# A change to a kernel

A Trainium2 kernel in raw Bass. Each change is traced through the code before it is run; then its result is given, and at the end why.

## The inputs

From the reference program:

~~~python
D_MODEL = 1024
BATCH = 1
SEQ = 512
DEPTH = 1
CHUNK = 64
CONV_WIDTH = 512
CONV_KERNEL = 31
RWKV_WIDTH = 512
RWKV_HEAD = 64
RWKV_HEADS = RWKV_WIDTH // RWKV_HEAD
LORA_W = 64
LORA_A = 64
LORA_G = 128
N_EXPERTS = 64
TOP_K = 8
N_GROUPS = 8
TOPK_GROUPS = 4
D_EXPERT = 256
D_SHARED = 256
ROUTED_SCALE = 2.5
EXPERT_BLOCK = 256
RMS_EPS = 1e-6
LN_EPS = 1e-5
GN_EPS = 64e-5
COL_CONV = 2 * CONV_WIDTH
COL_RWKV = 3 * RWKV_WIDTH + LORA_W + LORA_A + LORA_G
COL_GATE = 2 * D_MODEL
D_IN = COL_CONV + COL_RWKV + COL_GATE
kernel_name = 'hybrid_conv_rwkv7_moe_stream_encoder'
_drawn_inputs = setup_inputs
def setup_inputs(seed: int = 0) -> dict:
    key = jax.random.key(seed)
    keys = jax.random.split(key, 40)
    counter = [0]
    def nk():
        k = keys[counter[0]]
        counter[0] += 1
        return k
    def nrm(shape, scale):
        return jax.random.normal(nk(), shape, jnp.float32) * scale
    def gain(shape):
        return 1.0 + nrm(shape, 0.05)
    L, D, CW, RW = DEPTH, D_MODEL, CONV_WIDTH, RWKV_WIDTH
    return {
        'x': nrm((BATCH, SEQ, D), 1.0),
        'c': nrm((BATCH, D), 1.0),
        'w_ada': nrm((L, D, 6 * D), 0.5 * D ** -0.5),
        'b_ada': nrm((L, 6 * D), 0.02),
        'norm_mix_pre': gain((L, D)),
        'norm_mix_post': gain((L, D)),
        'norm_ffn_pre': gain((L, D)),
        'norm_ffn_post': gain((L, D)),
        'w_in': nrm((L, D, D_IN), D ** -0.5),
        'mu_shift': jax.random.uniform(nk(), (L, COL_RWKV), jnp.float32),
        'conv_w': nrm((L, CONV_KERNEL, CW), CONV_KERNEL ** -0.5),
        'conv_b': nrm((L, CW), 0.02),
        'conv_ln_g': gain((L, CW)),
        'conv_ln_b': nrm((L, CW), 0.02),
        'p_conv': nrm((L, CW, D), CW ** -0.5),
        'w0': nrm((L, RW), 1.0) - 1.5,
        'w2': nrm((L, LORA_W, RW), LORA_W ** -0.5),
        'a0': nrm((L, RW), 0.5),
        'a2': nrm((L, LORA_A, RW), 0.5 * LORA_A ** -0.5),
        'g2': nrm((L, LORA_G, RW), LORA_G ** -0.5),
        'k_k': 0.85 + nrm((L, RW), 0.05),
        'k_a': gain((L, RW)),
        'r_k': nrm((L, RWKV_HEADS, RWKV_HEAD), 0.1),
        'gn_g': gain((L, RW)),
        'gn_b': nrm((L, RW), 0.02),
        'p_rwkv': nrm((L, RW, D), RW ** -0.5),
        'w_o': nrm((L, D, D), D ** -0.5),
        'w_router': nrm((L, D, N_EXPERTS), D ** -0.5),
        'b_router': nrm((L, N_EXPERTS), 0.01),
        'we_gate': nrm((L, N_EXPERTS, D, D_EXPERT), D ** -0.5),
        'we_up': nrm((L, N_EXPERTS, D, D_EXPERT), D ** -0.5),
        'we_down': nrm((L, N_EXPERTS, D_EXPERT, D), D_EXPERT ** -0.5),
        'ws_gate': nrm((L, D, D_SHARED), D ** -0.5),
        'ws_up': nrm((L, D, D_SHARED), D ** -0.5),
        'ws_down': nrm((L, D_SHARED, D), D_SHARED ** -0.5),
    }
def setup_inputs(seed=0):
    import zlib
    import numpy as np
    out = dict(_drawn_inputs(seed))
    spreads = {}
    factors = {'norm_ffn_post': 4.123, 'conv_b': 2.874, 'conv_ln_b': 3.646, 'k_k': 3.247, 'gn_b': 5.184}
    for name, (base, spread) in spreads.items():
        noise = np.random.default_rng([zlib.crc32(name.encode()), seed]).standard_normal(out[name].shape)
        drawn = base * np.exp(spread * noise) if base else spread * noise
        out[name] = __import__('jax').numpy.asarray(drawn.astype(out[name].dtype))
    for name, factor in factors.items():
        out[name] = (out[name] * factor).astype(out[name].dtype)
    return out
~~~

## The kernel

This version passes the check below. Parts that the changes do not touch are left out, as marked.

~~~python
from contextlib import ExitStack
import concourse.bass as bass
from concourse import mybir
F32 = mybir.dt.float32
F32R = mybir.dt.float32r
BF16 = mybir.dt.bfloat16
I32 = mybir.dt.int32
U32 = mybir.dt.uint32
ALU = mybir.AluOpType
ACT = mybir.ActivationFunctionType
AX = mybir.AxisListType
P = 128
D = 1024
S = 512
KD = D // P
NT = S // P
# ... lines 17 to 24 left out
COL_GATE = 2 * D
NE, NG, PER, TOPK, TOPG = 64, 8, 8, 8, 4
# ... lines 27 to 30 left out
N = 512
class Link:
    def __init__(self, engine, semaphore):
        self.engine, self.semaphore, self.count = engine, semaphore, 0
    def sign(self, instruction):
        self.count += 1
        instruction.then_inc(self.semaphore, 1)
        return self.count
    def wait(self, count=None):
        self.engine.wait_ge(self.semaphore, self.count if count is None else count)
# ... lines 41 to 43 left out
class Memory:
    def __init__(self, nc, stack):
        self.nc, self.stack, self.semaphores = nc, stack, []
    def sb(self, name, shape, dtype=F32):
        return self.stack.enter_context(self.nc.sbuf_tensor(name, shape, dtype))
    def bank(self, name, shape=None):
        return self.stack.enter_context(self.nc.psum_tensor(name, shape or [P, N], F32))
    def sem(self, name):
        self.semaphores.append(self.nc.alloc_semaphore(name=name))
        return self.semaphores[-1]
    def reset_semaphores(self):
        self.nc.clear_and_free_semaphores(self.semaphores)
        self.nc.all_engine_barrier()
# ... lines 57 to 66 left out
ADA = 6 * D // N
N_WIDE = ADA + 2 * len(GAINS)
IN_SLICES = ([(o, N) for o in range(0, COL_CONV, N)]
             + [(COL_CONV + o, N) for o in range(0, 3 * RW, N)]
             + [(COL_CONV + COL_RWKV + o, N) for o in range(0, COL_GATE, N)]
# ... lines 72 to 94 left out
def mod_part(keep, i):
    return keep.mod[:, i * N:i * N + N] if i < ADA - 2 else keep.gate2[:, (i - ADA + 2) * N:(i - ADA + 3) * N]
def project(nc, w, keep, mix):
    with ExitStack() as stack:
        m = Memory(nc, stack)
        with ExitStack() as first_use:
            mf = Memory(nc, first_use)
            ring = mf.sb("ring1", [P, RING1, KD, N])
            x = mf.sb("x1", [P, NT, D])
            hT = mf.sb("hT", [P, KD, S])
        ring_lo = m.sb("ring_lo", [P, RING1, KD, N], F32R)
# ... lines 106 to 110 left out
        acc = m.sb("ada_acc", [P, 2, N])
# ... lines 112 to 115 left out
        wide = m.sb("wide", [N_WIDE, N])
# ... lines 117 to 125 left out
        s_slot = [m.sem(f"p1_slot{i}_in") for i in range(RING1)]
# ... lines 127 to 145 left out
        def slot_wait(engine, item):
            n = STREAM_AT[item]
            engine.wait_ge(s_slot[n % RING1], 16 * (n // RING1 + 1))
# ... lines 149 to 152 left out
        def free_wait(engine, item):
            kind, i = item
            if kind == "ada":
                engine.wait_ge(s_adam, i + 1)
            else:
                engine.wait_ge(s_z, z_end[i])
# ... lines 159 to 168 left out
        def _(sp):
            sp.dma_start(crow[:, :], w["c"][0].rearrange("(r n) -> r n", n=P)).then_inc(s_crow, 16)
            sp.dma_start(wide[0:ADA, :], w["b_ada"][0].rearrange("(r n) -> r n", n=N)).then_inc(s_wide, 16)
            for g, name in enumerate(GAINS):
                sp.dma_start(wide[ADA + 2 * g:ADA + 2 * g + 2, :],
                              w[name][0].rearrange("(r n) -> r n", n=N)).then_inc(s_wide, 16)
            sp.dma_start(x[:, :, :], w["x"][0].rearrange("(t p) d -> p t d", p=P)).then_inc(s_x, 16)
            for n, (kind, i) in enumerate(STREAM):
                if n >= RING1:
                    free_wait(sp, STREAM[n - RING1])
                if kind == "ada":
                    at, width, source = i * N, N, w["w_ada"][0]
# ... lines 181 to 200 left out
        def _(act):
            link = Link(act, s_a)
            for name, count in VEC_ROWS:
# ... lines 204 to 207 left out
                act.dma_start(vrows[r:r + count, :], src.rearrange("(r n) -> r n", n=P)).then_inc(s_vrows, 16)
# ... lines 209 to 216 left out
            act.activation(mean_sq[:, :], sums[:, :], ACT.Copy, scale=1.0 / D, bias=RMS_EPS).then_inc(s_sq, 1)
# ... lines 218 to 263 left out
        def _(pe):
# ... lines 265 to 290 left out
            def mod_columns(i):
                pe.wait_ge(s_mod, i + 1)
                for j in range(i * N // P, (i + 1) * N // P):
# ... lines 294 to 323 left out
            for n, (s, t) in enumerate(Z_TILES):
# ... lines 325 to 333 left out
                cs = slice(n % 2 * P, n % 2 * P + P)
                for k in range(KD):
# ... lines 336 to 338 left out
                    for i, (weights, h) in enumerate(((w_hi[:, n // 2 % 2, k, cs], h_hi), (w_hi[:, n // 2 % 2, k, cs], h_lo),
                                                      (w_lo[:, k, cs], h_hi))):
# ... lines 341 to 436 left out
def rwkv(nc, w, keep, mix):
    with ExitStack() as stack:
        m = Memory(nc, stack)
# ... lines 440 to 458 left out
        B = 32
# ... lines 460 to 475 left out
        psum = m.bank("all_banks", [P, 8 * N])
# ... lines 477 to 521 left out
        def bank(i):
            return psum[:, i * N:(i + 1) * N]
        def two(i, parts=slice(0, P)):
            return psum[parts, i * N:(i + 2) * N].rearrange("p (h t) -> p h t", h=HEADS)
# ... lines 526 to 531 left out
        def span(c):
            return slice(c * P, (c + 1) * P)
        def half(q):
            return slice(HD * q, HD * q + HD)
# ... lines 536 to 539 left out
        BLOCKS32 = ((slice(32, 64), slice(0, 32)), (slice(96, 128), slice(64, 96)))
# ... lines 541 to 588 left out
        def _(act):
# ... lines 590 to 650 left out
            def take_z32(c):
# ... lines 652 to 654 left out
                for rows, cols in BLOCKS32:
                    act.activation(Z[rows, :, cols], two(4, rows)[:, :, cols], ACT.Copy).then_inc(s_z32A, 1)
            def take_x32(c):
                act.wait_ge(s_x32, c + 1)
                for rows, cols in BLOCKS32:
                    act.activation(XS[rows, c, :, cols], two(6, rows)[:, :, cols], ACT.Copy).then_inc(s_x32A, 1)
            def take_xt32(c):
                act.wait_ge(s_xt32, c + 1)
                for cols, rows in BLOCKS32:
                    act.activation(XTS[rows, c, :, cols], two(4, rows)[:, :, cols], ACT.Copy).then_inc(s_xt32A, 1)
            def take_z64(c):
                act.wait_ge(s_z64, c + 1)
                act.activation(Z[HD:P, :, 0:HD], two(6, slice(HD, P))[:, :, 0:HD], ACT.Copy).then_inc(s_z64A, 1)
            def take_xt64(c):
                act.wait_ge(s_xt64, c + 1)
                act.activation(XTS[0:HD, c, :, HD:P], two(4, slice(0, HD))[:, :, HD:P], ACT.Copy).then_inc(s_xt64A, 1)
# ... lines 671 to 674 left out
            def conv_root():
                act.wait_ge(s_cvarV, 1)
                count = link.sign(act.activation(conv_stat[:, :], conv_stat[:, :], ACT.Ln))
                link.wait(count)
# ... lines 679 to 919 left out
        def _(dve):
# ... lines 921 to 987 left out
            for b in range(P // B):
                rows = slice(B * b, B * b + B)
                V.transpose(L32[rows, :, :], every[rows, :, rows].rearrange("p c t -> p t c")).then_inc(s_L32, 1)
# ... lines 991 to 1002 left out
            for j in range(B - 1):
                rows, cols = B - 1 - j, j + 1
                product = rank1[:, 0:rows * cols].rearrange("p (i k) -> p i k", k=cols)
                link(V.tensor_tensor(product, wide(L32[:, j + 1:, j:j + 1], [P, rows, cols]), wide(X32[:, j:j + 1, 0:cols], [P, rows, cols]),
                                     ALU.mult))
                added = V.tensor_tensor(X32[:, j + 1:, 0:cols], X32[:, j + 1:, 0:cols], product, ALU.add)
# ... lines 1009 to 1019 left out
            for b in range(P // B):
                rows = slice(B * b, B * b + B)
                V.transpose(x_out[rows, :, rows].rearrange("p c t -> p t c"),
                            X32[rows, :, :].rearrange("p i k -> p k i")).then_inc(s_X32, 1)
            mask(LAST_C, 0)
            for b in range(P // B):
                rows = slice(B * b, B * b + B)
                V.transpose(xt_out[rows, :, rows].rearrange("p c t -> p t c"), X32[rows, :, :]).then_inc(s_X32, 1)
# ... lines 1028 to 1103 left out
MAXB = NE + S * TOPK // P - 1
NO_TOKEN, NO_ROW = 8 * S, 16 * S * TOPK
BIG = 1e30
def merge_route(nc, w, keep, mix, moe):
    with ExitStack() as stack:
        m = Memory(nc, stack)
# ... lines 1110 to 1137 left out
        before = old(P)
# ... lines 1139 to 1145 left out
        s_pc, s_pr, s_wo, s_x = (m.sem(f"p3_{n}_in") for n in ("p_conv", "p_rwkv", "w_o", "x"))
# ... lines 1147 to 1161 left out
        s_x1, s_xg = m.sem("p3_x1"), m.sem("p3_x1_gained")
# ... lines 1163 to 1178 left out
        def cols(half):
            return slice(half * N, half * N + N)
        @block.sync
        def _(sp):
# ... lines 1183 to 1196 left out
            moe.load_gate_up(sp, 0, 0)
            for t in range(NT):
                sp.wait_ge(s_x1, 2 * t + 2)
                sp.dma_start(keep.x1_dram[t * P:(t + 1) * P, :], x[:, t, :]).then_inc(s_st, 16)
                sp.wait_ge(s_h2, t + 1)
                sp.dma_start(keep.h2_dram[t * P:(t + 1) * P, :], h2[:, t, :]).then_inc(s_st, 16)
            moe.load_gate_up(sp, 1, 1)
            moe.load_gate_up(sp, 2, 2)
            sp.wait_ge(s_done, 1)
            sp.wait_ge(s_wr, 32)
            moe.load_gate_up(sp, 3, 3)
            sp.wait_ge(s_dn, NT)
            for b in range(moe.RING - 1):
                moe.load_down(sp, b, b)
# ... lines 1211 to 1234 left out
        def _(act):
# ... lines 1236 to 1246 left out
            def mean(kind, t):
                link(act.activation(mean_sq[:, kind, t:t + 1], sums[:, kind, t, 0:1], ACT.Identity, bias=sums[:, kind, t, 1:2]))
                act.activation(mean_sq[:, kind, t:t + 1], mean_sq[:, kind, t:t + 1], ACT.Copy, scale=1.0 / D,
                               bias=RMS_EPS).then_inc(s_mean, 1)
            def out_squares(t):
                for half in range(2):
# ... lines 1253 to 1260 left out
                    act.sem_inc(s_osq, 1)
                mean(0, t)
            def x1_squares(t):
                for half in range(2):
                    act.wait_ge(s_x1, 2 * t + half + 1)
                    link(act.activation(stat, x[:, t, cols(half)], ACT.Square, accum_out=sums[:, 1, t, half:half + 1]))
# ... lines 1267 to 1295 left out
            for t in range(NT):
# ... lines 1297 to 1304 left out
                for half in range(2):
                    act.activation(moe.shared[:, t, cols(half)], bank[5 + half][:, :], ACT.Copy).then_inc(s_dnA, 1)
        @block.tensor
        def _(pe):
# ... lines 1309 to 1332 left out
            def out_half(t, half):
                if t >= 2:
                    pe.wait_ge(s_og, 2 * (t - 2) + half + 1)
                for k in range(KD):
                    mm = pe.matmul(bank[(2 * t + half) % 4][:, :], gates[:, k, t * P:(t + 1) * P],
                                   w_o[:, k, cols(half)], start=(k == 0), stop=(k == KD - 1))
# ... lines 1339 to 1364 left out
            def shared_down(t):
# ... lines 1366 to 1376 left out
                for half in range(2):
                    for k in range(2):
                        mm = pe.matmul(bank[5 + half][:, :], hT[:, t % 2, k, :], wsd[:, k, cols(half)],
# ... lines 1380 to 1419 left out
        def _(dve):
# ... lines 1421 to 1458 left out
            link.sign(V.tensor_scalar(tokf[:, 2, :], tokf[:, 0, :], float(TOPK), float(-NO_ROW), ALU.mult, ALU.add))
            dve.wait_ge(s_x, 16)
            gt, g2row, shift = keep.mod[:, 2 * D:3 * D], keep.mod[:, 4 * D:5 * D], keep.mod[:, 3 * D:4 * D]
            def out_gated(t):
                for half in range(2):
                    dve.wait_ge(s_osq, 2 * t + half + 1)
                    V.tensor_tensor(h2[:, t, cols(half)], bank[(2 * t + half) % 4][:, :], gt[:, cols(half)], ALU.mult).then_inc(s_og, 1)
            def x1_made(t):
                dve.wait_ge(s_r, 2 * t + 1)
                for half in range(2):
                    dve.wait_ge(s_og, 2 * t + half + 1)
                    V.scalar_tensor_tensor(out=x[:, t, cols(half)], in0=h2[:, t, cols(half)], scalar=rstd[:, 0, t:t + 1],
                                           in1=x[:, t, cols(half)], op0=ALU.mult, op1=ALU.add).then_inc(s_x1, 1)
            def h2_made(t):
                dve.wait_ge(s_x1, 2 * t + 2)
# ... lines 1474 to 1558 left out
            link(V.tensor_scalar(left, sel, -1.0, 4.0 * S, ALU.add, ALU.mult))
            link.sign(V.tensor_tensor(moe.place[:, :, :], left, bank[7][:, 0:NT * NE].rearrange("p (t e) -> p t e", t=NT), ALU.add))
            link(V.tensor_copy(cnt, bank[7][:, NT * NE:(NT + 1) * NE]))
            link(V.tensor_scalar(more, cnt, float(P), None, ALU.is_gt))
            for j in range(2, NT):
                link(V.tensor_scalar(part, cnt, float(j * P), None, ALU.is_gt))
                link(V.tensor_tensor(more, more, part, ALU.add))
            link(V.tensor_tensor_scan(ends, keep.ones[:, 0:NE], more, float(NE), ALU.mult, ALU.add))
            link(V.tensor_copy(moe.n_blocks[0:1, :], ends[0:1, NE - 1:NE]))
            hidden(2)
            link(V.tensor_scalar(done_, ends, pf[:, 0:1], None, ALU.is_le))
            link(V.tensor_tensor(part, done_, more, ALU.mult))
            link(V.tensor_reduce(bf[:, 2:3], done_, AX.X, ALU.add))
            link(V.tensor_reduce(bf[:, 3:4], part, AX.X, ALU.add))
            link(V.tensor_scalar(bf[:, 3:4], bf[:, 3:4], -1.0, pf[:, 0:1], ALU.mult, ALU.add))
            link(V.tensor_scalar(bf[:, 3:4], bf[:, 3:4], float(1 - NE), float(P), ALU.add, ALU.mult))
            link(V.tensor_scalar(bf[:, 2:3], bf[:, 2:3], float(NE - 1), None, ALU.min))
            link(V.tensor_scalar(part[:, 0:1], pf, float(NE), None, ALU.is_lt))
            link(V.tensor_scalar(bf[:, 3:4], bf[:, 3:4], 0.0, float(S - P), ALU.max, ALU.min))
            link(V.tensor_scalar(part[:, 1:2], part[:, 0:1], -1.0, 1.0, ALU.mult, ALU.add))
            link(V.tensor_tensor(bf[:, 1:2], bf[:, 3:4], part[:, 1:2], ALU.mult))
            link(V.tensor_tensor(bf[:, 2:3], bf[:, 2:3], part[:, 1:2], ALU.mult))
            link(V.tensor_tensor(part[:, 2:3], pf, part[:, 0:1], ALU.mult))
            V.tensor_tensor(bf[:, 0:1], bf[:, 2:3], part[:, 2:3], ALU.add).then_inc(s_blk, 1)
            hidden(3)
            dve.wait_ge(s_blkp, 1)
            V.tensor_copy(moe.blocks[0:1, :, :].rearrange("p a b -> p (a b)"), bank[0][0:1, 0:2 * P]).then_inc(s_done, 1)
def plan_experts(nc, m, w, keep, moe):
    moe.RING = 4
    with ExitStack() as first_use:
        raw = Memory(nc, first_use)
        gate_up = [moe.x1] + [raw.sb(f"gate_up{i}", [P, NT, D]) for i in range(1, moe.RING)]
    low = [moe.low0] + [m.sb(f"gate_up_low{i}", [P, 2, KD, DE], F32R) for i in range(1, moe.RING)]
    moe.gate_up = [t[:, :, :].rearrange("p a d -> p (a d)").rearrange("p (j k n) -> p j k n", j=2, k=KD) for t in gate_up]
    moe.low = low
    order = (2, 1, 0, 3)
    moe.gate_up, moe.low = [moe.gate_up[i] for i in order], [moe.low[i] for i in order]
    moe.down = m.sb("down_ring", [P, moe.RING, 2, D])
    moe.place = m.sb("place", [P, NT, NE])
    moe.parts = m.sb("table_parts", [P, NT, NE, 3, 3], BF16)
    moe.iota = m.sb("iota", [P, S])
    moe.blocks = m.sb("blocks", [1, 2, P], I32)
    moe.n_blocks = m.sb("n_blocks", [1, 1], I32)
    moe.offsets = m.sb("offsets", [P, 2])
    moe.xg = m.sb("xg", [P, 4, D])
    moe.s_gate_up = [m.sem(f"expert_gate_up{i}_in") for i in range(moe.RING)]
    moe.s_down = [m.sem(f"expert_down{i}_in") for i in range(moe.RING)]
    moe.rows = nc.dram_tensor("expert_rows", (S * TOPK, D), F32, kind="Internal").ap()
    halves = [w["we_gate"][0].rearrange("e (p k) n -> e p k n", k=KD), w["we_up"][0].rearrange("e (p k) n -> e p k n", k=KD)]
    last = w["we_down"][0].rearrange("e (p k) n -> e p k n", k=2)
    def of(part, expert):
        return part[expert] if isinstance(expert, int) else part[bass.ds(expert, 1)].rearrange("a p k n -> (a p) k n")
    def load_gate_up(engine, expert, slot):
        for j, part in enumerate(halves):
# ... lines 1613 to 1619 stand in the diff
        RING = moe.RING
        hot = m.sb("hot", [P, 2, NT, P], BF16)
        column = m.sb("column", [P, 2, NT, 9], BF16)
        number = m.sb("number", [P, 4, 3])
        tokens = m.sb("tokens", [P, 4, 1], U32)
        row_ids = m.sb("row_ids", [P, 4, 1], U32)
        x_hi, x_lo = m.sb("x_hi", [P, 2, KD, P], F32R), m.sb("x_lo", [P, 2, KD, P], F32R)
        w_hi = m.sb("gate_up_high", [P, 2, 2, KD, DE], F32R)
        sig = m.sb("sig5", [P, 2, DE])
        hid = m.sb("hid", [P, 2, DE])
        hT = m.sb("hT5", [P, 2, 2, P])
        y = m.sb("y5", [P, 2, D])
        carrier = m.sb("carrier", [1, 2])
        px = [m.bank(f"px{i}") for i in range(2)]
        pgu = [m.bank(f"p_gate_up{i}") for i in range(2)]
        py = [m.bank(f"py{i}") for i in range(2)]
        ph, pid = m.bank("ph"), m.bank("pid")
        s_gather, s_scatter = m.sem("p5_gather_may_start"), m.sem("p5_scatter_may_start")
        s_hot = m.sem("p5_one_hot")
        s_hi, s_lo = m.sem("p5_weights_high"), m.sem("p5_weights_low")
        s_id = m.sem("p5_numbers_product")
        s_sum = m.sem("p5_numbers_whole")
        s_num, s_rows = m.sem("p5_token_numbers"), m.sem("p5_row_numbers")
        s_xg = [m.sem(f"p5_gathered{i}") for i in range(4)]
        s_x = m.sem("p5_x_turned")
        s_xhi, s_xlo = m.sem("p5_x_high"), m.sem("p5_x_low")
        s_gu = m.sem("p5_gate_up")
# ... lines 1647 to 1653 stand in the diff
        STEPS = (MAXB + 3) // 4 * 4
        PIECES = 4
        def exact(ap):
            return ap.bitcast(F32)
        def piece(i):
            return slice(i * KD // PIECES, (i + 1) * KD // PIECES)
        def steps(engine, stages, last=None):
            most = max(lead for lead, _ in stages)
            for i in range(-most, 4):
                for lead, code in stages:
                    if i + lead >= 0 and (i >= 0 or i + lead < lead):
                        code(i + lead, i + lead, True)
            with engine.Fori(1, MAIN // 4) as turn:
                for u in range(4):
                    for lead, code in stages:
                        code(4 * turn + (u + lead), u + lead, True)
            count = engine.value_load(moe.n_blocks[0:1, 0:1], min_val=NE, max_val=MAXB)
            with engine.Fori(MAIN // 4, STEPS // 4) as turn:
                with engine.If(4 * turn < count):
                    for u in range(4):
                        for lead, code in stages:
                            with engine.If(4 * turn + (u + lead) < count):
                                code(4 * turn + (u + lead), u + lead, False)
                                if last is not None and lead == 0:
                                    last(4 * turn + u, u)
        def split_of(engine, semaphore, b, i):
            engine.wait_ge(semaphore, PIECES * b + (i + 1))
        def taken(engine, semaphore, b, back):
            if isinstance(b, int) and b < back:
                return
            engine.wait_ge(semaphore, b - back + 1)
        def slot_done(engine, semaphores, b, u, per):
            if isinstance(b, int):
                engine.wait_ge(semaphores[b % 4], per * (b // 4 + 1))
            else:
                engine.wait_ge(semaphores[u % 4], per // 4 * b + (per - per // 4 * (u % 4)))
        def scattered(engine, b, u):
            if isinstance(b, int):
                engine.wait_ge(s_out[b % 2], 16 * (b // 2 + 1))
            else:
                engine.wait_ge(s_out[u % 2], 8 * b + (16 - 8 * (u % 2)))
        def left(engine, b, u):
            if isinstance(b, int) and b < 2:
                return
            scattered(engine, b - 2, u % 2)
        @block.sync
        def _(sp):
            def weights(b, u):
                sp.wait_ge(s_gu, b + (1 - RING))
                moe.load_gate_up(sp, b, u)
                if not (isinstance(b, int) and b == RING):
                    sp.wait_ge(s_y, b - RING)
                moe.load_down(sp, b - 1, (u - 1) % RING)
            for u in range(RING):
                weights(RING + u, u)
            with sp.Fori(2, NE // RING) as turn:
                for u in range(RING):
                    weights(RING * turn + u, u)
            sp.wait_ge(s_y, NE - RING)
            moe.load_down(sp, NE - 1, (NE - 1) % RING)
            count = sp.value_load(moe.n_blocks[0:1, 0:1], min_val=NE, max_val=MAXB)
            with sp.Fori(NE // RING, STEPS // RING) as turn:
                with sp.If(RING * turn < count):
                    for u in range(RING):
                        with sp.If(RING * turn + u < count):
                            expert = sp.value_load(moe.blocks[0:1, 0, bass.ds(RING * turn + u, 1)], min_val=0, max_val=NE - 1)
                            sp.wait_ge(s_gu, RING * turn + (u - RING + 1))
                            moe.load_gate_up(sp, expert, u)
# ... lines 1722 to 1729 stand in the diff
            def carry_wait(semaphore, b, place):
                taken(pool, semaphore, b, 1)
                nc.gpsimd.tensor_tensor(carrier[0:1, place:place + 1], moe.offsets[0:1, 0:1], moe.offsets[0:1, 0:1],
                                        ALU.add).then_inc(semaphore, 1)
            def gather(b, u, first):
                pool.wait_ge(s_num, b + 1)
                taken(pool, s_x, b, 4)
                carry_wait(s_gather, b, 0)
                pool.indirect_dma_start(moe.xg[:, u % 4, :], None, keep.h2_dram,
                                        bass.IndirectOffsetOnAxis(tokens[:, u % 4, 0:1], 0),
                                        bounds_check=last_token, oob_is_err=False).then_inc(s_xg[u % 4], 16)
            def scatter(b, u, first):
                pool.wait_ge(s_rows, b + 1)
                pool.wait_ge(s_yA, b + 1)
                pool.wait_ge(s_yV, b + 1)
                carry_wait(s_scatter, b, 1)
# ... lines 1746 to 1751 stand in the diff
                def code(b, u, first):
                    if i == 0:
                        slot_done(act, moe.s_gate_up, b, u, 32)
                        taken(act, s_gu, b, 2)
                    act.activation(w_hi[:, u % 2, :, piece(i), :], moe.gate_up[u % RING][:, :, piece(i), :], ACT.Copy).then_inc(s_hi, 1)
                return code
            def sigmoid(b, u, first):
                act.wait_ge(s_gu, b + 1)
                taken(act, s_hid, b, 2)
                act.activation(sig[:, u % 2, :], pgu[u % 2][:, 0:DE], ACT.Sigmoid).then_inc(s_sig, 1)
            def x_high(b, u, first):
                act.wait_ge(s_x, b + 1)
                taken(act, s_gu, b, 2)
                for half in range(2):
                    act.activation(x_hi[:, u % 2, 4 * half:4 * half + 4, :], px[half][:, :].rearrange("p (k s) -> p k s", k=4),
                                   ACT.Copy).then_inc(s_xhi, 1)
            def hiddenT(b, u, first):
                act.wait_ge(s_h, b + 1)
                taken(act, s_y, b, 2)
                act.activation(hT[:, u % 2, :, :], ph[:, 0:2 * P].rearrange("p (k s) -> p k s", k=2), ACT.Copy).then_inc(s_hA, 1)
            def y_half(b, u, first):
                act.wait_ge(s_y, b + 1)
                left(act, b, u)
                act.activation(y[:, u % 2, 0:N], py[0][:, :], ACT.Copy).then_inc(s_yA, 1)
            steps(act, [(2, high(0)), (2, high(1)), (0, hiddenT), (2, high(2)), (2, high(3)), (1, sigmoid), (2, x_high), (0, y_half)])
        @block.tensor
        def _(pe):
            def gate_up(part):
                def code(b, u, first):
                    if part == 0:
                        pe.wait_ge(s_xlo, 2 * b + 2)
                        taken(pe, s_hid, b, 2)
                    for i in range(part * PIECES // 2, (part + 1) * PIECES // 2):
                        split_of(pe, s_hi, b, i)
                        split_of(pe, s_lo, b, i)
                        for k in range(i * KD // PIECES, (i + 1) * KD // PIECES):
                            for n, (x, weights) in enumerate(((x_hi, w_hi[:, u % 2, :, k, :]), (x_lo, w_hi[:, u % 2, :, k, :]),
                                                              (x_hi, moe.low[u % RING][:, :, k, :]))):
                                mm = pe.matmul(pgu[u % 2][:, :], x[:, u % 2, k, :], weights, start=(k == 0 and n == 0),
                                               stop=(k == KD - 1 and n == 2))
                    if part == 1:
                        mm.then_inc(s_gu, 1)
                return code
            def turn_x(b, u, first):
                slot_done(pe, s_xg, b, u, 16)
                if not (isinstance(b, int) and b == 0):
                    pe.wait_ge(s_xlo, 2 * b)
                rows = moe.xg[:, u % 4, :].rearrange("p (d k) -> p k d", k=KD)
                for k in range(KD):
                    mm = pe.transpose(px[k // 4][:, (k % 4) * P:(k % 4 + 1) * P], rows[:, k, :], keep.ident[:, :])
                mm.then_inc(s_x, 1)
            def turn_hidden(b, u, first):
                pe.wait_ge(s_hid, b + 1)
                taken(pe, s_hA, b, 1)
                rows = hid[:, u % 2, :].rearrange("p (d k) -> p k d", k=2)
                for k in range(2):
                    mm = pe.transpose(ph[:, k * P:(k + 1) * P], rows[:, k, :], keep.ident[:, :])
# ... lines 1809 to 1815 left out
            def down(b, u, first):
# ... lines 1817 to 1821 left out
                for half in range(2):
                    for k in range(2):
                        mm = pe.matmul(py[half][:, :], hT[:, u % 2, k, :], weights[:, k, half * N:half * N + N],
                                       start=(k == 0), stop=(k == 1))
                mm.then_inc(s_y, 1)
            steps(pe, [(1, gate_up(0)), (0, turn_hidden), (1, gate_up(1)), (2, turn_x), (4, numbers), (0, down)])
        @block.vector
        def _(dve):
            V = nc.vector
            def silu(b, u, first):
                dve.wait_ge(s_sig, b + 1)
                V.scalar_tensor_tensor(out=sig[:, u % 2, :], in0=pgu[u % 2][:, 0:DE], scalar=number[:, u % 4, 0:1], in1=sig[:, u % 2, :],
                                       op0=ALU.mult, op1=ALU.mult).then_inc(s_t, 1)
            def hidden(b, u, first):
                dve.wait_ge(s_gu, b + 1)
                dve.wait_ge(s_t, b + 1)
                taken(dve, s_h, b, 2)
                V.tensor_tensor(hid[:, u % 2, :], sig[:, u % 2, :], pgu[u % 2][:, DE:2 * DE], ALU.mult).then_inc(s_hid, 1)
            def low(i):
                def code(b, u, first):
                    split_of(dve, s_hi, b, i)
                    V.tensor_tensor(moe.low[u % RING][:, :, piece(i), :], moe.gate_up[u % RING][:, :, piece(i), :],
                                    exact(w_hi[:, u % 2, :, piece(i), :]), ALU.subtract).then_inc(s_lo, 1)
                return code
            def x_low(b, u, first):
                for half in range(2):
                    dve.wait_ge(s_xhi, 2 * b + (half + 1))
                    ks = slice(4 * half, 4 * half + 4)
                    V.tensor_tensor(x_lo[:, u % 2, ks, :], px[half][:, :].rearrange("p (k s) -> p k s", k=4),
                                    exact(x_hi[:, u % 2, ks, :]), ALU.subtract).then_inc(s_xlo, 1)
            def numbers(b, u, first):
                dve.wait_ge(s_id, b + 1)
                taken(dve, s_x, b, 4)
                V.tensor_reduce(number[:, u % 4, :], pid[:, 0:9].rearrange("p (v j) -> p v j", j=3), AX.X, ALU.add).then_inc(s_sum, 1)
                dve.wait_ge(s_sum, b + 1)
                V.tensor_tensor(tokens[:, u % 4, :], number[:, u % 4, 1:2], moe.offsets[:, 0:1], ALU.add).then_inc(s_num, 1)
            def row_numbers(b, u, first):
                dve.wait_ge(s_num, b + 1)
                V.tensor_tensor(row_ids[:, u % 4, :], number[:, u % 4, 2:3], moe.offsets[:, 1:2], ALU.add).then_inc(s_rows, 1)
            def places(b, u, first):
                expert, start = b, 0
                if not first:
                    expert = dve.value_load(moe.blocks[0:1, 0, bass.ds(b, 1)], min_val=0, max_val=NE - 1)
                    start = dve.value_load(moe.blocks[0:1, 1, bass.ds(b, 1)], min_val=0, max_val=S - P)
                taken(dve, s_id, b, 2)
                V.tensor_copy(column[:, u % 2, :, :].unsqueeze(2),
                              moe.parts[:, :, bass.ds(expert, 1), :, :].rearrange("p t e v j -> p t e (v j)"))
                V.tensor_tensor(hot[:, u % 2, :, :], moe.iota[:, bass.ds(start, P)].unsqueeze(1).to_broadcast([P, NT, P]),
                                moe.place[:, :, bass.ds(expert, 1)].to_broadcast([P, NT, P]), ALU.is_equal).then_inc(s_hot, 1)
            def y_half(b, u, first):
                dve.wait_ge(s_y, b + 1)
                left(dve, b, u)
                V.tensor_copy(y[:, u % 2, N:2 * N], py[1][:, :]).then_inc(s_yV, 1)
            steps(dve, [(2, low(0)), (2, low(1)), (4, places), (2, low(2)), (1, silu), (1, hidden), (2, low(3)), (2, x_low), (4, numbers),
                        (1, row_numbers), (0, y_half)])
def combine(nc, w, keep, moe, out):
# ... lines 1878 to 1892 stand in the diff
        s_half, s_whole, s_r = m.sem("p6_half_squares"), m.sem("p6_squares"), m.sem("p6_rstd")
# ... lines 1894 to 1912 stand in the diff
                    sp.dma_start(out[0, t * P:(t + 1) * P, cols(half)], x1[:, t, cols(half)]).then_inc(s_st, 16)
            sp.wait_ge(s_st, 16 * 2 * NT)
        @block.tensor
        def _(pe):
            for t in range(NT):
                for half in range(2):
                    pe.matmul(bank[2 * t + half][:, :], keep.ident[:, :], moe.shared[:, t, cols(half)], start=True, stop=False)
                    pe.wait_ge(s_pe_in[t + half if t == LAST else t], 16)
                    for j in range(H):
                        mm = pe.matmul(bank[2 * t + half][:, :], keep.ident[:, :], rows[:, t, j, cols(half)],
                                       start=False, stop=(j == H - 1))
                    mm.then_inc(s_sum, 1)
        @block.gpsimd
        def _(pool):
            for t in range(NT):
                pool.wait_ge(s_whole, t + 1)
                pool.tensor_tensor(rstd[:, t:t + 1], whole[:, t:t + 1], keep.power[:, 0:1], ALU.pow).then_inc(s_r, 1)
        @block.scalar
        def _(act):
            link = Link(act, s_a)
            for t in range(NT):
                act.wait_ge(s_y, 2 * t + 1)
                if t:
                    link.wait()
                act.activation(sq[:, 0, :], y[:, t, cols(0)], ACT.Square, accum_out=first[:, t, 0:1]).then_inc(s_half, 1)
                act.wait_ge(s_half, t + 1)
                link.sign(act.activation(first[:, t, 1:2], first[:, t, 0:1], ACT.Copy, bias=D * RMS_EPS))
                act.wait_ge(s_y, 2 * t + 2)
                link(act.activation(sq[:, 1, :], y[:, t, cols(1)], ACT.Square, accum_out=second[:, t:t + 1]))
                act.activation(whole[:, t:t + 1], second[:, t:t + 1], ACT.Identity, bias=first[:, t, 1:2]).then_inc(s_whole, 1)
        @block.vector
        def _(dve):
            V = nc.vector
            gt = keep.gate2
            trees = [0, 0]
            def tree(t, cs):
                V.tensor_tensor(rows[:, t, H:H + 2, cs], rows[:, t, H:H + 2, cs], rows[:, t, H + 2:TOPK, cs],
                                ALU.add).then_inc(s_pair, 1)
                trees[0] += 1
                dve.wait_ge(s_pair, trees[0])
                V.tensor_tensor(rows[:, t, H, cs], rows[:, t, H, cs], rows[:, t, H + 1, cs], ALU.add).then_inc(s_tree, 1)
                trees[1] += 1
            def add(t, half):
                dve.wait_ge(s_tree, trees[1])
                dve.wait_ge(s_sum, 2 * t + half + 1)
                V.tensor_tensor(y[:, t, cols(half)], rows[:, t, H, cols(half)], bank[2 * t + half][:, :], ALU.add).then_inc(s_y, 1)
            def gated(t, half):
                dve.wait_ge(s_y, 2 * t + half + 1)
                V.scalar_tensor_tensor(out=scaled[:, t, cols(half)], in0=y[:, t, cols(half)], scalar=D ** 0.5, in1=gt[:, cols(half)],
# ... lines 1962 to 1967 stand in the diff
                                           in1=x1[:, t, cols(half)], op0=ALU.mult, op1=ALU.add).then_inc(s_o, 1)
            for t in range(LAST):
                dve.wait_ge(s_dve_in[t], 16)
                tree(t, slice(0, D))
                for half in range(2):
                    add(t, half)
                for half in range(2):
                    gated(t, half)
                finish(t)
            for half in range(2):
                dve.wait_ge(s_dve_in[LAST + half], 16)
                tree(LAST, cols(half))
                add(LAST, half)
            for half in range(2):
                gated(LAST, half)
            finish(LAST)
class Names:
    pass
def layer(nc, w, out):
    with ExitStack() as stack:
        m = Memory(nc, stack)
        keep = Names()
        keep.gate2 = m.sb("gate2_row", [P, D])
        keep.ident = m.sb("ident", [P, P])
        keep.ones = m.sb("ones", [P, P])
        keep.power = m.sb("power", [P, 8])
        keep.vec = m.sb("vec", [P, N_VEC])
        keep.one_minus_mu = m.sb("one_minus_mu", [P, NZ_RWKV])
        keep.silu_c = m.sb("silu_c", [P, KD])
        keep.x1_dram = nc.dram_tensor("x1_rows", (S, D), F32, kind="Internal").ap()
        keep.h2_dram = nc.dram_tensor("h2_rows", (S, D), F32, kind="Internal").ap()
        with ExitStack() as mix_stack:
            mm = Memory(nc, mix_stack)
            mix = Names()
            keep.mod = mm.sb("mod", [P, 5 * D])
            mix.gates = mm.sb("gates", [P, NZ_GATE, S])
            mix.zr = mm.sb("zr", [P, NZ_RWKV, S])
            mix.co = mm.sb("co", [P, RT_, S])
            mix.taps = mm.sb("taps", [P, N_TAP])
            project(nc, w, keep, mix)
            mix.late = mm.sb("gate_r_and_bonus", [P, 2, RT_, S])
            mix.gate_r, mix.bonus = mix.late[:, 0, :, :], mix.late[:, 1, :, :]
            rwkv(nc, w, keep, mix)
            mix.p_conv, mix.p_rwkv = mm.sb("p_conv", [P, RT_, D]), mm.sb("p_rwkv", [P, RT_, D])
            mix.headones, mix.br = mm.sb("headones3", [P, P]), mm.sb("b_router", [P, NE])
            mix.sums = mm.sb("sums3", [P, 2, NT, 2])
            mix.mean_sq, mix.rstd = mm.sb("mean_sq3", [P, 2, NT]), mm.sb("rstd3", [P, 2, NT])
            mix.w_o = mm.sb("w_o", [P, KD, D])
            mix.x = mm.sb("x3", [P, NT, D])
            mix.tail = mm.sb("squares_and_h2T", [P, KD, S])
        moe = Names()
        moe.shared = m.sb("shared", [P, NT, D])
# ... lines 2020 to 2025 stand in the diff
            merge_route(nc, w, keep, mix, moe)
            experts(nc, w, keep, moe)
        combine(nc, w, keep, moe, out)
_INS = ["x", "c", "w_ada", "b_ada", "norm_mix_pre", "norm_mix_post", "norm_ffn_pre", "norm_ffn_post", "w_in",
        "mu_shift", "conv_w", "conv_b", "conv_ln_g", "conv_ln_b", "p_conv", "w0", "w2", "a0", "a2", "g2", "k_k",
        "k_a", "r_k", "gn_g", "gn_b", "p_rwkv", "w_o", "w_router", "b_router", "we_gate", "we_up", "we_down",
        "ws_gate", "ws_up", "ws_down"]
def kernel(**inputs):
    import numpy as np
    import concourse.bacc as bacc
    from concourse.bass_utils import run_bass_kernel_spmd
    nc = bacc.Bacc("TRN2", target_bir_lowering=False, num_devices=1)
    arrays, w = {}, {}
    for name in _INS:
        a = np.ascontiguousarray(inputs[name])
        arrays[f"in_{name}"] = a
        w[name] = nc.dram_tensor(f"in_{name}", a.shape, mybir.dt.from_np(a.dtype), kind="ExternalInput").ap()
    out = nc.dram_tensor("out_rows", (1, S, D), F32, kind="ExternalOutput").ap()
    layer(nc, w, out)
    result = run_bass_kernel_spmd(nc, [arrays], core_ids=[0])
    return result.results[0]["out_rows"]
~~~

## The check

Each version is built for the chip and then run in the instruction-level simulator with its race detector on. The run must end, and the outputs must be finite and agree with the reference within bounds. A version can fail by a data race, a semaphore race, a deadlock, NaN or inf, wrong values, a read of memory that it has not written, or a refusal by the build. The simulator fills memory that was never written with NaN and refuses most reads of bytes that still belong to an earlier tile.

## Change 1, to the kernel above

~~~diff
--- before.py
+++ after.py
@@ -1613,7 +1613,18 @@
             engine.dma_start(moe.gate_up[slot][:, j, :, :], of(part, expert)).then_inc(moe.s_gate_up[slot], 16)
     def load_down(engine, expert, slot):
         engine.dma_start(moe.down[:, slot, :, :], of(last, expert)).then_inc(moe.s_down[slot], 16)
-    moe.load_gate_up, moe.load_down = load_gate_up, load_down
+    expert_rows = moe.rows.rearrange("(t p j) d -> t p j d", p=P, j=TOPK)
+    def load_rows(engine):
+        H, LAST = TOPK // 2, NT - 1
+        for t in range(LAST):
+            for j, landed in ((0, moe.s_pe_in), (H, moe.s_dve_in)):
+                engine.dma_start(moe.row_tiles[:, t, j:j + H, :], expert_rows[t][:, j:j + H, :]).then_inc(landed[t], 16)
+        for half in range(2):
+            cs = slice(half * N, half * N + N)
+            for j, landed in ((0, moe.s_pe_in), (H, moe.s_dve_in)):
+                engine.dma_start(moe.row_tiles[:, LAST, j:j + H, cs],
+                                 expert_rows[LAST][:, j:j + H, cs]).then_inc(landed[LAST + half], 16)
+    moe.load_gate_up, moe.load_down, moe.load_rows = load_gate_up, load_down, load_rows
 def experts(nc, w, keep, moe):
     with ExitStack() as stack:
         m = Memory(nc, stack)
@@ -1647,7 +1658,7 @@
         s_sig, s_t, s_hid = m.sem("p5_sigmoid"), m.sem("p5_silu"), m.sem("p5_hidden")
         s_h, s_hA = m.sem("p5_hidden_turned"), m.sem("p5_hiddenT")
         s_y, s_yA, s_yV = m.sem("p5_down"), m.sem("p5_y_by_scalar"), m.sem("p5_y_by_vector")
-        s_x1 = m.sem("p5_x1_in")
+        s_landed = m.sem("p5_all_rows_landed")
         s_out = [m.sem(f"p5_scattered{i}") for i in range(2)]
         block = stack.enter_context(nc.Block())
         MAIN = NE - 4
@@ -1722,8 +1733,9 @@
                             sp.wait_ge(s_y, RING * turn + (u - RING + 1))
                             moe.load_down(sp, expert, u)
             sp.wait_ge(s_y, count)
-            sp.dma_start(moe.x1[:, :, :], keep.x1_dram.rearrange("(t p) d -> p t d", p=P)).then_inc(s_x1, 16)
-            sp.wait_ge(s_x1, 16)
+            sp.dma_start(moe.x1[:, :, :], keep.x1_dram.rearrange("(t p) d -> p t d", p=P)).then_inc(moe.s_x1, 16)
+            sp.wait_ge(s_landed, 1)
+            moe.load_rows(sp)
         @block.gpsimd
         def _(pool):
             last_token, last_row = pool.to_reg(S - 1), pool.to_reg(S * TOPK - 1)
@@ -1746,6 +1758,7 @@
                 pool.indirect_dma_start(moe.rows, bass.IndirectOffsetOnAxis(row_ids[:, u % 4, 0:1], 0), y[:, u % 2, :], None,
                                         bounds_check=last_row, oob_is_err=False).then_inc(s_out[u % 2], 16)
             steps(pool, [(4, gather), (0, scatter)], lambda b, u: scattered(pool, b, u))
+            pool.sem_inc(s_landed, 1)
         @block.scalar
         def _(act):
             def high(i):
@@ -1878,15 +1891,14 @@
     with ExitStack() as stack:
         m = Memory(nc, stack)
         H = TOPK // 2
-        rows = m.sb("rows6", [P, NT, TOPK, D])
-        x1 = moe.x1
+        m.sb("rows_kept6", [P, NT, TOPK, D])
+        rows, x1 = moe.row_tiles, moe.x1
         y, scaled = m.sb("y6", [P, NT, D]), m.sb("scaled6", [P, NT, D])
         sq = m.sb("sq6", [P, 2, N])
         first, second = m.sb("first_half6", [P, NT, 2]), m.sb("second_half6", [P, NT])
         whole, rstd = m.sb("whole6", [P, NT]), m.sb("rstd6", [P, NT])
         bank = [m.bank(f"e{i}") for i in range(2 * NT)]
-        s_pe_in = [m.sem(f"p6_tensor_rows{t}_in") for t in range(NT + 1)]
-        s_dve_in = [m.sem(f"p6_vector_rows{t}_in") for t in range(NT + 1)]
+        s_pe_in, s_dve_in, s_x1 = moe.s_pe_in, moe.s_dve_in, moe.s_x1
         s_sum = m.sem("p6_tensor_sum")
         s_pair, s_tree = m.sem("p6_pairs"), m.sem("p6_tree")
         s_y, s_gt = m.sem("p6_y"), m.sem("p6_y_gated")
@@ -1894,19 +1906,11 @@
         s_o, s_st = m.sem("p6_out"), m.sem("p6_stored")
         s_a = m.sem("p6_scalar_chain")
         block = stack.enter_context(nc.Block())
-        expert_rows = moe.rows.rearrange("(t p j) d -> t p j d", p=P, j=TOPK)
         LAST = NT - 1
         def cols(half):
             return slice(half * N, half * N + N)
         @block.sync
         def _(sp):
-            for t in range(LAST):
-                sp.dma_start(rows[:, t, 0:H, :], expert_rows[t][:, 0:H, :]).then_inc(s_pe_in[t], 16)
-                sp.dma_start(rows[:, t, H:TOPK, :], expert_rows[t][:, H:TOPK, :]).then_inc(s_dve_in[t], 16)
-            for half in range(2):
-                sp.dma_start(rows[:, LAST, 0:H, cols(half)], expert_rows[LAST][:, 0:H, cols(half)]).then_inc(s_pe_in[LAST + half], 16)
-                sp.dma_start(rows[:, LAST, H:TOPK, cols(half)],
-                             expert_rows[LAST][:, H:TOPK, cols(half)]).then_inc(s_dve_in[LAST + half], 16)
             for t in range(NT):
                 for half in range(2):
                     sp.wait_ge(s_o, 2 * t + half + 1)
@@ -1962,6 +1966,7 @@
                                        op0=ALU.mult, op1=ALU.mult).then_inc(s_gt, 1)
             def finish(t):
                 dve.wait_ge(s_r, t + 1)
+                dve.wait_ge(s_x1, 16)
                 for half in range(2):
                     dve.wait_ge(s_gt, 2 * t + half + 1)
                     V.scalar_tensor_tensor(out=x1[:, t, cols(half)], in0=scaled[:, t, cols(half)], scalar=rstd[:, t:t + 1],
@@ -2020,6 +2025,11 @@
         with ExitStack() as first_use:
             moe.x1 = Memory(nc, first_use).sb("x1_again", [P, NT, D])
         moe.low0 = m.sb("gate_up_low0", [P, 2, KD, DE], F32R)
+        with ExitStack() as last_use:
+            moe.row_tiles = Memory(nc, last_use).sb("rows6", [P, NT, TOPK, D])
+        moe.s_pe_in = [m.sem(f"p6_tensor_rows{t}_in") for t in range(NT + 1)]
+        moe.s_dve_in = [m.sem(f"p6_vector_rows{t}_in") for t in range(NT + 1)]
+        moe.s_x1 = m.sem("p6_x1_in")
         with ExitStack() as moe_stack:
             me = Memory(nc, moe_stack)
             plan_experts(nc, me, w, keep, moe)
~~~

### Trace

1. Hunks in order.
- `plan_experts`: new `load_rows`, ten DMAs from `moe.rows` into `moe.row_tiles`, on `moe.s_pe_in[0..4]` and `moe.s_dve_in[0..4]`.
- `experts`: `s_x1` replaced by `s_landed`.
- SP tail of `experts`: the x1 load signs `moe.s_x1`, its wait goes; SP waits `s_landed >= 1`, then calls `load_rows`.
- Pool: `pool.sem_inc(s_landed, 1)` after `steps`.
- `combine`: `rows` becomes `moe.row_tiles`; a placeholder `rows_kept6` of the same shape is allocated; the three semaphore names come from `moe`.
- `combine` SP: the ten row loads removed.
- `finish`: `dve.wait_ge(s_x1, 16)` added.
- `layer`: `rows6` [128, 4, 8, 1024] fp32 allocated after `low0` and released at once; eleven semaphores made on the outer `m`.

2. Which bytes is `row_tiles`? Its size is 4·8·1024·4 = 131072 bytes per partition. `x1_again` (16384 bytes) is released and `low0` [P, 2, 8, 256] (16384 bytes) follows it, so x1 and low0 share bytes; the scheme rests on stack placement. Call B the address after `low0`. `row_tiles` covers B to B+128 KiB and is released, so `plan_experts` starts again at B. In `combine`, `moe_stack` is closed and `rows_kept6` is the first allocation, at B with the same size, so `y6` and the rest lie above the rows. Peak space in `combine` is unchanged.

3. What `plan_experts` and `experts` put from B on, in KiB:
- `gate_up1..3` and `low1..3` (aliased): 0 to 48
- `down_ring` 4·2·1024·4 bytes: 48 to 80
- `place` 1: 80 to 81
- `parts` 4·64·9·2 = 4608 bytes: 81 to 85.5
- `iota` 2: to 87.5
- `blocks` 1024 bytes: 87.5 to 88.5; `n_blocks`, `offsets` just after
- `xg` 16: about 88.6 to 104.6
- `hot` 2, `column`, `number`, `tokens`, `row_ids`: to about 106.9
- `x_hi`, `x_lo` 8 each: to about 122.9
- `w_hi` 32: to about 154.9; `sig`, `hid`, `hT`, `y5`, `carrier` above.

Each `t` of `row_tiles` is 32 KiB, each H half 16. The load t=2, j=4 writes 80 to 96 (`place`, `parts`, `iota`, `blocks`, `n_blocks`, start of `xg`). The t=3 loads write 96 to 128 (`xg` to the start of `w_hi`). `y5` lies outside. All these bytes are now overwritten inside the `experts` block.

4. Are the scatters done before `load_rows` reads `moe.rows`? `sem_inc` runs on the sequencer. The Trainium skill, "PSUM — Partial Sum Buffer", warns that a sequencer increment is no completion signal, so here, with no drain of Pool ahead of it, only explicit waits before it count. Those come from `last`: `scattered(pool, b, u)` for lead 0 in the final loop. MAIN = 60, STEPS = (95+3)//4·4 = 96, and count >= 64, so turn 15 (b = 60..63) always runs.
- b=60, u=0: `s_out[0] >= 8·60+16 = 496` = 16·31, the even blocks 0..60.
- b=61, u=1: `s_out[1] >= 488+8 = 496`, the odd blocks 1..61.
- b=63, u=3: `s_out[1] >= 504+8 = 512` = 16·32.

Each parity has one scatter in flight, because `y_half` calls `left`, which waits for block b−2. The wait for count−1 and count−2 therefore covers every scatter, and the DRAM read is ordered behind them through `s_landed`.

5. Are the tensor users of the aliased bytes done? Let L = count−1. Scatter L waits `s_yA`, `s_yV`, `s_rows >= L+1`. `s_yA` follows `s_y`, which PE signs after `down(L)`; the lines at the head of `down` are left out, but its operand `hT` comes through `s_hA`, `s_h`, `s_hid`, `s_gu`. `gate_up(L)` waited `s_hi`, `s_lo`, `s_xlo`, which closes `high`, `low`, `x_low`, `x_high`, `turn_x` and, through `slot_done(pe, s_xg…)`, the gathers into `xg`. `s_rows` follows `s_num`, `s_id`, and so `places`. Stages with a lead are guarded by `4*turn+(u+lead) < count`, so no block past L runs. SP also waits `s_y >= count`. Weight DMAs are consumed by `slot_done`. These accesses sit upstream of `s_landed`.

6. The register loads of `n_blocks` and `blocks`. Every engine runs `value_load(moe.n_blocks…)` before its final loop. Pool's load precedes its `sem_inc`, SP's precedes `load_rows`, both on the same sequencer. ACT, PE and DVE each load count before turn 15, and their `If` tests need the value, so `y_half(L)` on ACT and DVE and `down(L)` on PE are issued only after it arrives; their signed completions lead to `s_landed`. `places` loads `expert` and `start` for its own copy and compare, and the compare signs `s_hot`. The column copy in `places` has no increment of its own; it precedes the signed compare on DVE, as before the change, and later DVE signatures follow. After L the engines only test the `count` register, so overwriting `n_blocks` alters nothing.

7. Who writes `row_tiles` under that name before the first read? `load_rows`: t=0..2 fill j 0:4 and 4:8 over all 1024 columns; t=3 fills both column halves of both groups. PE waits `s_pe_in[t + half if t == LAST else t] >= 16`: indices 0, 1, 2, then 3 and 4. DVE waits `s_dve_in[t]` and `s_dve_in[LAST + half]`. `landed[LAST + half]` gives the same mapping, one DMA per semaphore, so 16 has one source. `rows_kept6` is never read or written. The slices equal the removed ones, plain fp32 on the SP queue.

8. Do the semaphores survive the phase boundary? `reset_semaphores` clears only `self.semaphores` of its own `Memory`. The eleven new ones belong to the layer's `m`, not to those of `experts` or `combine`. Where the resets are called is left out. `s_landed` has one increment and one wait, both inside the block, before its end. The removed `s_x1` wait was the only wait on a DMA at SP's tail; its semaphore left the phase's list with it, so no clear meets an increment in flight. Eleven longer-lived semaphores are small against the 256 on the core, of which some are reserved (the Trainium skill, "Trainium Kernel Development and Optimization"); the busiest phase's count is not printed.

9. DMAs in flight at the block's end. The x1 load writes low0's bytes after `s_y >= count`, as before. Its first reader in `combine` is `finish`, now behind `dve.wait_ge(s_x1, 16)`; the SP stores follow `s_o`. The repeated wait for t = 1..3 passes at once. `combine`'s writes to its own tensors (`y6`, `scaled6`, `sq6`, statistics) are above B+128 KiB and touch nothing in flight. The removed SP block held no waits.

10. Deadlock? Pool's final waits depend on `s_y`, `s_yA`, `s_yV`, all fed by weight loads SP issues before `wait_ge(s_landed, 1)`. Pool needs nothing SP issues later, so no cycle forms.

11. Weighing. No fault is certain. The riskiest new access is the load of t=2, j=4 and t=3 over `blocks`, `n_blocks`, `xg`, `x_hi` and `w_hi` inside the same block. It is closed by `sp.wait_ge(s_landed, 1)`, backed by `scattered(pool, b, u)` for the last blocks. Remaining risk: the detector not crediting the register loads of ACT, PE or DVE, or the unsigned column copy, as ordered, which would show as a data race. The forecast is a pass.

Verdict before the run: it passes the check (chance of passing: 66 in 100).

### Result

The version failed with a data race.

~~~text
RaceCondition: Single-core race (core 0)
WRITE(rows6) without proper synchronization with prior op READ(offsets) which is Pool instruction #346, but this WRITE is only synchronized with Pool instructions through #344. The current op is SDMA packets on HWDGE queue of SP (qSPDynamicHW) engines 0,1,2,3,4,5,6,7,8,9,10,11,12,13,14,15 (#261 on engine 0).
Prior Instruction I-4970 :  PL TensorTensor wait:S[p5_scatter_may_start]>=R[Pool_tmp_4962] out=[dt.float32@carrier_set+1:[[2, 1], [1, 1]]] in=[dt.float32@offsets_set:[[2, 1], [1, 1]], dt.float32@offsets_set:[[2, 1], [1, 1]]] op=AluOpType.add  update:S[p5_scatter_may_start]++1
Current Instruction I-4693 :  SP DMACopy out=[dt.float32@rows6_set+20480:[[32768, 128], [1, 4096]]] in=[dt.float32@expert_rows_set+2101248:[[8192, 128], [1, 4096]]] queue=qSPDynamicHW mode=Copy oob_is_err=True cce_op=AluOpType.bypass single_packet=False ant_dge_precooked=True  update:S[p6_vector_rows2_in]+=16
~~~

## Trying a fix

The write is the `load_rows` DMA with t=2, j=4: offset 2·8192 + 4·1024 = 20480 elements, 80 KiB into `rows6`, semaphore `p6_vector_rows2_in`. Its 16 KiB reach `offsets`, near 88.5 KiB. The unordered read is Pool #346, the `carry_wait` add of `scatter`, which reads `moe.offsets` and signs `s_scatter`. Only the next block's `taken` waits for that signature, so the last block's has no waiter. The scatter DMA follows the add merely in issue order, so `scattered` proves the transfer, not the add; `pool.sem_inc(s_landed, 1)` hands on Pool only through #344. Early `load_rows` exposed this. A repair can wait for `s_scatter` to reach b+1 before `s_landed`; the `last` callback has b. The final gather's add has the same slip, but precedes this add on Pool, on the same partition.

~~~diff
--- before.py
+++ after.py
@@ -1758,5 +1758,8 @@
                 pool.indirect_dma_start(moe.rows, bass.IndirectOffsetOnAxis(row_ids[:, u % 4, 0:1], 0), y[:, u % 2, :], None,
                                         bounds_check=last_row, oob_is_err=False).then_inc(s_out[u % 2], 16)
-            steps(pool, [(4, gather), (0, scatter)], lambda b, u: scattered(pool, b, u))
+            def settled(b, u):
+                scattered(pool, b, u)
+                pool.wait_ge(s_scatter, b + 1)
+            steps(pool, [(4, gather), (0, scatter)], settled)
             pool.sem_inc(s_landed, 1)
         @block.scalar
~~~

The last executed callback has b = count−1, so Pool waits for `s_scatter >= count`, all the scatter adds, before `s_landed` is raised. The gather adds lie earlier on Pool. No deadlock is added: the awaited add is issued before its wait and depends on nothing later. No memory or semaphore is added. The remaining risk is another reader hidden by this report, such as a `blocks` register load or the `column` copy, but each has a later signed instruction on its engine. Chance of passing: 82 in 100.

The patched version passed the check.

The run confirms that waiting for each `s_scatter` signature in `settled` removes the race and hides no second one; the patched version was not run on a chip. The patch cures the fault. In the final loop each block but the last now waits for a value that the next block's `taken` asks for anyway, after `scattered`, so nothing of the change is given up. A wait in `scatter` after `carry_wait` would also serve, at every block.

## Why change 1 failed

The deciding rule is that the completion of a DMA issued from Pool after a compute instruction, with no wait that covers that instruction and no explicit drain between the two, does not credit that instruction as complete. The message read beside the code shows it, and the Trainium skill, "PSUM — Partial Sum Buffer", adds that an increment by the sequencer signals dispatch, not completion. Before the change the row loads stood in the block of `combine`, behind the end of the `experts` block.

By the code only the checker objects: no printed line reads `carrier`, so a spoiled operand would reach no output (not run on a chip).

The trace in hindsight. Step 3 placed `offsets` correctly ("`n_blocks`, `offsets` just after"), then dropped it from the list for the t=2, j=4 load: "`place`, `parts`, `iota`, `blocks`, `n_blocks`, start of `xg`". No step listed its readers. Step 5 ended "These accesses sit upstream of `s_landed`" without visiting Pool's compute instructions, and step 4 applied "only explicit waits before it count" to the scatter DMAs alone. It was assumed that Pool touched aliased bytes only through DMAs and the register load of step 6, although `carry_wait` is printed. Step 11 named the right DMA but wrongly called it closed by `sp.wait_ge(s_landed, 1)`. The byte ranges and the `s_out` counts (496, 496, 512) recount correctly. The residual risks of step 11, the register loads and the unsigned column copy, stand unchanged in the patched version, which settles them for the checker only.

To carry over. When a load into aliased SBUF bytes moves ahead of a block's end, list every tensor in the overwritten range and every reader and writer of each, dummy instructions that only carry a wait included. For each compute instruction among them, find a wait, direct or through a chain of waits, on the increment of its last trip or of a later compute instruction on that engine, or an explicit drain of that engine behind it and before the engine's signal. A wait on the previous trip does not cover it, nor does a wait on a DMA that was issued afterwards without waiting for it.
